# A change to a kernel

A Trainium2 kernel in Tile. Each change is traced through the code before it is run; then its result is given, and at the end why.

## The inputs

From the reference program:

~~~python
D_MODEL = 1024
BATCH = 1
SEQ = 1024
DEPTH = 2
HEAD_DIM = 64
HEADS_MLA = 4
HEADS_DIL = 8
HEADS_DSA = 4
D_MIX = (HEADS_MLA + HEADS_DIL + HEADS_DSA) * HEAD_DIM
Q_LORA = 256
KV_LORA = 128
MLA_NOPE = 64
MLA_ROPE = 32
MLA_V = HEAD_DIM
DIL_PAIRS = ((128, 1), (512, 4), (2048, 16))
IDX_HEADS = 8
IDX_DIM = 32
DSA_TOPK = 256
D_FF = 2816
CONV_WIDTH = 3
ROPE_THETA = 500000.0
ROT_FRAC = 4
BLOCK = 128
NORM_EPS = 1e-6
DIL_PAD = 16 * BLOCK
IN_SPLITS = (Q_LORA, KV_LORA, MLA_ROPE,
             3 * HEADS_DIL * HEAD_DIM,
             3 * HEADS_DSA * HEAD_DIM,
             IDX_HEADS * IDX_DIM, IDX_DIM, IDX_HEADS)
N_IN = sum(IN_SPLITS)
kernel_name = "hybrid_mla_dilated_dsa_convffn"
_drawn_inputs = setup_inputs
def setup_inputs(seed: int = 0) -> dict:
    key = jax.random.key(seed)
    ks = jax.random.split(key, 16)
    f32 = jnp.float32
    def nrm(k, shape, scale):
        return jax.random.normal(k, shape, f32) * scale
    def gain(k, shape):
        return 1.0 + 0.02 * jax.random.normal(k, shape, f32)
    L = DEPTH
    return {
        "x": nrm(ks[0], (BATCH, SEQ, D_MODEL), 1.0),
        "g_attn": gain(ks[1], (L, D_MODEL)),
        "w_in": nrm(ks[2], (L, D_MODEL, N_IN), D_MODEL ** -0.5),
        "g_q_lat": gain(ks[3], (L, Q_LORA)),
        "w_uq": nrm(ks[4], (L, Q_LORA, HEADS_MLA * (MLA_NOPE + MLA_ROPE)), Q_LORA ** -0.5),
        "g_kv_lat": gain(ks[5], (L, KV_LORA)),
        "w_ukv": nrm(ks[6], (L, KV_LORA, HEADS_MLA * (MLA_NOPE + MLA_V)), KV_LORA ** -0.5),
        "w_o": nrm(ks[7], (L, D_MIX, D_MODEL), D_MIX ** -0.5),
        "g_ffn": gain(ks[8], (L, D_MODEL)),
        "w_up": nrm(ks[9], (L, D_MODEL, 2 * D_FF), D_MODEL ** -0.5),
        "conv_w": nrm(ks[10], (L, CONV_WIDTH, 2 * D_FF), CONV_WIDTH ** -0.5),
        "conv_b": nrm(ks[11], (L, 2 * D_FF), 0.01),
        "w_down": nrm(ks[12], (L, D_FF, D_MODEL), D_FF ** -0.5),
        "g_final": gain(ks[13], (D_MODEL,)),
    }
def setup_inputs(seed=0):
    import zlib
    import numpy as np
    out = dict(_drawn_inputs(seed))
    spreads = {}
    factors = {'g_attn': 4.487, 'g_q_lat': 8.0, 'g_kv_lat': 8.0, 'conv_b': 5.083, 'g_final': 2.743}
    for name, (base, spread) in spreads.items():
        noise = np.random.default_rng([zlib.crc32(name.encode()), seed]).standard_normal(out[name].shape)
        drawn = base * np.exp(spread * noise) if base else spread * noise
        out[name] = __import__('jax').numpy.asarray(drawn.astype(out[name].dtype))
    for name, factor in factors.items():
        out[name] = (out[name] * factor).astype(out[name].dtype)
    return out
~~~

## The kernel

This version passes the check below. Parts that the changes do not touch are left out, as marked.

~~~python
from contextlib import ExitStack
import numpy as np
import concourse.bass as bass
import concourse.tile as tile
from concourse import mybir
from concourse.masks import make_identity
F32 = mybir.dt.float32
F32R = mybir.dt.float32r
BF16 = mybir.dt.bfloat16
I32 = mybir.dt.int32
I8 = mybir.dt.int8
I16 = mybir.dt.int16
AF = mybir.ActivationFunctionType
ALU = mybir.AluOpType
DEPTH = 2
S = 1024
D = 1024
P = 128
NT = S // P
KD = D // P
FF = 2816
NFF = FF // P
NEG = -3.0e38
TOPK = 256
EPS = 1e-6
PP, AP, AA = ("pool", "pool"), ("act", "pool"), ("act", "alt")
WAE, WBE, UE = AP, AP, AP
WCE = (AA, PP, AA, PP, AP, PP)
FE = ("pool", "pool")
LE = ('dve', 'dve')
LW = ('pool', 'pool')
TOP = 143
PTS = [[(f"pt{i}{e}", 1, (i + 1) / 2) for i in range(8)] for e in range(2)]
at = lambda tag, *places: [(o, (tag, 1, 4)) for o in places]
LAYS = [(125.5, *[(f"sc{i}", 1, (i + 1) / 2) for i in range(2, 8)])]
# ... lines 36 to 38 left out
LAYM = [(0, ("QA0", 1, 4), ("QB0", 1, 4), ("KS0", 1, 4), ("otmp", 1, 2), PTS[0][0], PTS[0][1], PTS[0][2], PTS[0][3], ("caus", 1, 4),
        ("VS", 1, 4), PTS[0][4], PTS[0][5], PTS[0][6], PTS[0][7], ("ph", 2, 2), ("pl", 2, 2), ("mix", 2, 2), ("KL", 1, 4))]
LAY2 = [(0, ("QA0", 1, 4), ("QB0", 1, 4), ("KS0", 1, 4), ("kx", 1, 4), ("qx", 1, 4), ("dil", 1, 4), ("VS", 2, 4), ("ph", 3, 2),
        ("pl", 3, 2), ("otmp", 1, 2), PTS[1][0], PTS[1][1], PTS[1][2], PTS[1][3], ("mix", 2, 2)), (56, PTS[0][7], PTS[0][1],
        PTS[0][2], PTS[0][3], PTS[0][4], PTS[0][6], PTS[0][0], ("KS1", 1, 4), PTS[0][5]), (93.5, PTS[1][5], PTS[1][6], PTS[1][7],
        ("QA1", 1, 4), ("QB1", 1, 4), ("VS", 1, 4), PTS[1][4], ("caus", 1, 1))]
at2 = lambda tag, *places: [(o, (tag, 1, 2)) for o in places]
LAY3 = [*at("wo", 78, 82, 20, 12, 16, 0, 70, 8, 66, 4, 102, 106, 123, 127, 24, 28), *at2("wu", 56, 58, 60, 62, 64), *at("wp", 139, 0), *at("wq", 110, 66),
        *at("T3", 74, 86, 119, 131), *at("T1", 102, 106, 123, 127), *at("T2", 16, 20, 24, 28), *at("f1", 8, 70), *at("f2", 12, 4),
        *at("f4", 78, 82), *at("g1", 66), *at("act", 0, 4, 8), *at("wd", 66, 70, 78), *at("Y", 12, 82), *at("wr", 110, 139), *at("actl", 16, 20, 24, 28),
        *at("wdl", 102, 106, 123, 127), *at("wde", 86, 119, 131, 110), *at("gl", 74), *at("x", 32, 135, 36, 40, 44, 48, 52, 114), *at("t4", 90, 94, 98), *at("y",
        90, 94, 98), *at("gbc", 110), (118, ("cw", 1, 0.6875))]
CA = ('vector', 'vector', 'vector', 'vector')
CW = ('gpsimd', 'vector', 'vector', 'gpsimd')
HPD = 200
HPU = 0
B0 = dict(a=(0, 1, 2, 3, 4, 5), t="a", big=(6,))
B1 = {'a': (0, 1), 'm': (6, 2), 't': 'm', 'r': (3, 4, 5), 'q': (7,)}
BC = dict(a=(0, 1), r=(5, 2, 6, 3, 4), t="r", q=(7,))
BM = dict(a=(0, 1), at=(2, 7, 6), pr="at", s=(4, 3), o=(5,))
# ... lines 59 to 62 left out
HP = 120
HPN = 15
HPA = 500
HPH = 6
HP2 = 1000
NATT = 4
SW = 5
FIN = (10, 11)
M0 = 12
STEPS = (3, 6)
TC3 = 5
LAG = (2, 1)
PLAIN = 2
ORDL = (1, 6, 5, 2, 7, 3, 4)
ORD = (1, 6, 5, 2, 7, 4, 3)
QH = (6, 2, 0, 0, 4, 0)
ACT_TK = (7, 3, 2)
WBE = ('pool', 'pool')
def r32(ap):
    return ap.bitcast(F32)
class View:
    def __init__(self, tc, cut, top, *runs):
        slots, self.ring, self.n = {}, {}, {}
        for o, *tags in runs:
            for tag, n, kb in tags:
                for _ in range(n):
                    slots[o] = kb
                    self.ring.setdefault(tag, []).append(o)
                    o += kb
        self.ctx, self.pools = {"left": ExitStack(), "right": ExitStack()}, {}
        def slot(o, side, kb):
            pool = tc.tile_pool(name=f"at{int(o * 256)}", bufs=1, side=side, reuse_waits="tile")
            self.pools[o] = self.ctx[side].enter_context(pool), int(kb * 256)
# ... lines 96 to 101 left out
    def tile(self, shape, dtype, name=None, tag=None):
        ring, k = self.ring[tag], self.n.get(tag, 0)
        self.n[tag] = k + 1
        pool, w = self.pools[ring[k % len(ring)]]
        n = int(np.prod(shape[1:]))
        t = pool.tile([shape[0], n], dtype, name=name or tag, tag="s", padded_shape=[P, 2 * w if dtype == BF16 else w])
        if len(shape) > 2:
            d = "abcd"[:len(shape) - 1]
            t = t.rearrange(f"p ({' '.join(d)}) -> p {' '.join(d)}", **dict(zip(d, shape[1:])))
        return t
    def close(self, *sides):
        for side in sides or ("left", "right"):
            self.ctx[side].close()
class Trunk:
    def __init__(self, ctx, tc, a):
        self.ctx, self.tc, self.nc, self.a = ctx, tc, tc.nc, a
        pool = lambda *x, **k: ctx.enter_context(tc.tile_pool(*x, **k))
        self.cons = pool(name="cons", bufs=1)
        self.main = pool(name="main", bufs=1)
        self.small = pool(name="small", bufs=1)
        self.psum = pool(name="psum", bufs=1, space=bass.MemoryType.PSUM).tile([P, 4096], F32, name="psum")
        self.dram = pool(name="dram", bufs=1, space=bass.MemoryType.DRAM)
        nc = self.nc
        self.ident = self.cons.tile([P, P], F32, name="ident")
        make_identity(nc, self.ident)
        self.one = self.cons.tile([P, 1], F32, name="one")
        nc.vector.memset(self.one, 1.0)
        self.mone = self.cons.tile([P, 1], F32, name="mone")
        nc.vector.memset(self.mone, -1.0)
        self.mhalf = self.cons.tile([P, 2], F32, name="mhalf")
        nc.vector.memset(self.mhalf, -0.5)
    def banks(self, **uses):
        self.ring = {}
        for u, b in uses.items():
            self.ring[u] = self.ring[b] if isinstance(b, str) else [b, 0]
    def bank(self, use, n=512):
        r = self.ring[use]
        k = r[0][r[1] % len(r[0])]
        r[1] += 1
        return self.psum[:, k * 512:k * 512 + n]
    def acc(self):
        return self.bank("a")
    def tr(self):
        return self.bank("t")
    def big(self):
        return self.bank("big", 1024)
    def sm(self, n=1, dt=F32, name="sm"):
        return self.small.tile([P, n], dt, name=name, tag=f"{name}{n}", bufs=6)
    def rstd(self, ss, n, dims):
        nc = self.nc
        ms = self.sm(n, name="ms")
        for c in range(n):
            nc.vector.tensor_scalar(ms[:, c:c + 1], ss[:, c:c + 1], 1.0 / dims[c], EPS,
                                    op0=ALU.mult, op1=ALU.add)
        rs = self.sm(n, name="rs")
        nc.gpsimd.tensor_tensor(rs, ms, self.mhalf[:, :n], op=ALU.pow)
        return rs
    def split(self, hi, lo, src, he, le):
        nc = self.nc
        if he == "act":
            nc.scalar.activation(hi, src, AF.Copy)
        elif he == "dve":
            nc.vector.tensor_copy(hi, src)
        else:
            nc.gpsimd.tensor_scalar(hi, src, 1.0, 0.0, op0=ALU.mult, op1=ALU.add)
        (nc.vector if le == "dve" else nc.gpsimd).tensor_tensor(lo, src, r32(hi), op=ALU.subtract)
    def rope(self, z, t, heads, width, off, half, tabs, pool, eng="vector"):
        nc = self.nc
# ... lines 170 to 174 left out
        ta = pool.tile(sh, F32, name="rope_a", tag="ra")
        tb = pool.tile(sh, F32, name="rope_b", tag="rb")
# ... lines 177 to 180 left out
    def hT_tile(self, hT, half, kg, part):
        key = (half, kg, part)
        if key not in hT:
            hT[key] = self.main.tile([P, 4, 512], F32R, name=f"hT{half}{kg}{part}", tag="hT", bufs=8)
        return hT[key]
    def norm_tile(self, xt, t, gbc, pool, hT, inplace=False):
        nc = self.nc
        xn = xt if inplace else pool.tile([P, D], F32, name="nrm", tag="t4")
# ... lines 189 to 195 left out
        for kg in range(2):
            ps = self.tr()
            for k in range(4):
                nc.tensor.transpose(ps[:, k * P:(k + 1) * P], xn[:, (kg * 4 + k) * P:(kg * 4 + k + 1) * P], self.ident)
            hi = self.hT_tile(hT, half, kg, 0)[:, :, c * P:(c + 1) * P]
            lo = self.hT_tile(hT, half, kg, 1)[:, :, c * P:(c + 1) * P]
            ps3 = ps.rearrange("p (k n) -> p k n", k=4)
            nc.scalar.activation(hi, ps3, AF.Copy)
            nc.vector.tensor_tensor(lo, ps3, r32(hi), op=ALU.subtract)
    def gain(self, src, pool, tag="gbc"):
        g = pool.tile([P, D], F32, name="gbc", tag=tag)
        self.nc.sync.dma_start(g, bass.AP(tensor=src.tensor, offset=src.offset, ap=[[0, P], [1, D]]))
        return g
    def load_split_in(self, l, segs, pool, engines, slot):
# ... lines 210 to 213 left out
        for kk in range(4):
            raw = self.main.tile([P, 2, 512], F32, name="raw", tag="raw", bufs=3)
            o = 0
            for a, b in segs:
                nc.sync.dma_start(raw[:, :, o:o + b - a], src[:, 2 * kk:2 * kk + 2, a:b])
                o += b - a
            he, le = engines
            wi.append(pool.tile([P, 2, 2, 384], F32R, name="wi", tag=f"w{slot}"))
            self.split(wi[kk][:, 0, :, :w], wi[kk][:, 1, :, :w], raw[:, :, :w], he,
                       ('dve', 'pool')[kk % 2] if le == "alt" else le)
        return wi, w
    def in_proj(self, hT, wc, t, after=None):
# ... lines 226 to 228 left out
        ps = self.acc()
        n = 0
        for k in range(KD):
            kg, kk = divmod(k, 4)
            hh = hT[half, kg, 0][:, kk, c * P:(c + 1) * P]
            hl = hT[half, kg, 1][:, kk, c * P:(c + 1) * P]
            hi, lo = wi[k // 2][:, 0, k % 2, :w], wi[k // 2][:, 1, k % 2, :w]
            for l_, r_ in ((hh, hi), (hh, lo), (hl, hi)):
                mm = nc.tensor.matmul(ps[:, :w], l_, r_, start=(n == 0), stop=(n == 3 * KD - 1))
                if n == M0 and after is not None:
                    self.tc.add_manual_dep(mm.ins, after.ins.name, mybir.DependencyInfo(
                        mybir.DependencyClass.Sync, mybir.DependencyReason.DATA), reason="pace")
                n += 1
        return ps
    def indexer(self, zi, sc, pool, causal_diag):
        nc = self.nc
        ki = pool.tile([P, S], F32R, name="ki", tag="ki")
        kx = pool.tile([P, NT, 2, 2, 32], F32R, name="kx", tag="t4")
        kin = zi[:, :, None, 256:288].to_broadcast([P, NT, 2, 32])
        nc.vector.tensor_copy(kx[:, :, :, 0], kin)
        nc.vector.tensor_tensor(kx[:, :, :, 1], kin, r32(kx[:, :, :, 0]), op=ALU.subtract)
        kx = r32(kx).rearrange("p t a b c -> p t (a b c)")
        for g in range(2):
            ps = self.tr()
            for c in range(4):
                nc.tensor.transpose(ps[:, c * P:(c + 1) * P], kx[:, 4 * g + c], self.ident)
            nc.scalar.activation(ki[:, g * 512:(g + 1) * 512], ps, AF.Copy)
        yield
        wi = self.small.tile([P, NT, 8], F32, name="wi", tag="wi", bufs=1)
        nc.vector.tensor_scalar(wi, zi[:, :, 288:296], 1.0 / 16.0, None, op0=ALU.mult)
        def qprep(h):
            qi = pool.tile([P, 768], F32R, name="qi", tag="qi")
            qx = pool.tile([P, NT - 2, 2, 2, 32], F32R, name="qx", tag="t4")
            qin = zi[:, 2:, None, 32 * h:32 * h + 32].to_broadcast([P, NT - 2, 2, 32])
            nc.vector.tensor_copy(qx[:, :, 0], qin)
            nc.gpsimd.tensor_tensor(qx[:, :, 1], qin, r32(qx[:, :, 0]), op=ALU.subtract)
            qx = r32(qx).rearrange("p t a b c -> p t (a b c)")
            for g in range(2):
                ps = self.bank("q")
                for c in range(3):
                    nc.tensor.transpose(ps[:, c * P:(c + 1) * P], qx[:, 3 * g + c], self.ident)
                nc.scalar.activation(qi[:, g * 384:(g + 1) * 384], ps[:, :384], AF.Copy)
            return qi
        qn = qprep(0)
        yield
        for h in range(8):
            qi, qn = qn, qprep(h + 1) if h < 7 else None
            yield
            for i in range(2, NT):
                wd = (i + 1) * P
                r = pool.tile([P, S], F32, name="relu", tag="t4")
                for n0 in range(0, wd, 512):
                    n1 = min(wd, n0 + 512)
                    ps = self.bank("r")
                    nc.tensor.matmul(ps[:, :n1 - n0], qi[:, (i - 2) * P:(i - 1) * P], ki[:, n0:n1], start=True, stop=True)
                    nc.scalar.activation(r[:, n0:n1], ps[:, :n1 - n0], AF.Relu)
                w = wi[:, i, h:h + 1]
# ... lines 286 to 293 left out
        st = lambda name, n, dt: self.small.tile([P, n], dt, name=name, tag=name, bufs=1)
# ... lines 295 to 305 left out
        def count(src, junk, out, thr, op):
            nc.vector.tensor_scalar(junk, src, thr, None, op0=op, op1=ALU.add, accum_out=out)
        cut, o, pack = {}, 2048, None
        for i in (*ve, None):
            wd = (i + 1) * P if i else (max(ve) + 1) * P
            if o + wd > 2048:
                pack, o = pool.tile([P, 2048], BF16, name="cut", tag="tk"), 0
# ... lines 313 to 318 left out
        for bit in range(31, -1, -1):
            w = -1.0 if bit == 31 else float(1 << bit)
            nxt = 1 << (bit - 1) if bit else 0
            for c in range(max(na, nv)):
                if c < na:
                    junk = self.main.tile([P, S], I8, name="junka", tag="junka", bufs=1)
# ... lines 325 to 337 left out
        nt_ = self.small.tile([P, NT, 8], F32, name="nt", tag="wi", bufs=1)[:, 0]
        def select(i):
            wd = (i + 1) * P
            sg, e = (pool.tile([P, S], F32, name="tk", tag="tk") for _ in range(2))
# ... lines 342 to 354 left out
        for c, i in enumerate(va):
            wd = (i + 1) * P
            t_ = ca[:, c:c + 1].bitcast(F32)
            b = pool.tile([P, S], F32, name="tk", tag="tk")
# ... lines 359 to 368 left out
    def mla_tile(self, t, ps, kpe, up, pool, outs):
# ... lines 370 to 372 left out
        cn = pool.tile([P, 384], F32, name="cn", tag="cn")
# ... lines 374 to 380 left out
        for k in range(3):
            nc.tensor.transpose(pt[:, k * P:(k + 1) * P], cn[:, k * P:(k + 1) * P], self.ident)
        ch = pool.tile([P, 384], F32R, name="ch", tag="ch")
        cl = pool.tile([P, 384], F32R, name="cl", tag="cl")
        nc.scalar.activation(ch, pt[:, :384], AF.Copy)
        nc.vector.tensor_tensor(cl, pt[:, :384], r32(ch), op=ALU.subtract)
        yield
        q = self.bank("m")
        n = 0
        for k in range(2):
            hh, hl = ch[:, k * P:(k + 1) * P], cl[:, k * P:(k + 1) * P]
            for l_, r_ in ((hh, uqh), (hh, uql), (hl, uqh)):
                nc.tensor.matmul(q[:, :384], l_, r_[:, k], start=(n == 0), stop=(n == 5))
                n += 1
        st = pool.tile([P, 4, P], F32, name="qst", tag="zst")
# ... lines 396 to 401 left out
        for n, (l_, r_) in enumerate(((hh, ukh), (hh, ukl), (hl, ukh))):
            nc.tensor.matmul(kv, l_, r_, start=(n == 0), stop=(n == 2))
        kv4 = kv.rearrange("p (h e) -> p h e", h=4)
        st = pool.tile([P, 4, P], F32, name="kst", tag="zst")
# ... lines 406 to 409 left out
        st = pool.tile([P, 4, 64], F32, name="vst", tag="zst")
        nc.scalar.activation(st, kv4[:, :, 64:], AF.Copy)
        nc.sync.dma_start(outs[2][:, t], st)
    def attn_prep(self, H, pool):
        nc = self.nc
        q, k = H["load"]()
        new = lambda tag: pool.tile([P, S], F32R, name=tag, tag=f"{tag}{H['par']}")
        QA, QB, KS = new("QA"), new("QB"), new("KS")
        if H["mla"]:
            KL = H["low"]()
            H["ops"] = ((QA, KS), (QA, KL), (QB, KS))
        else:
            H["ops"] = ((QA, KS), (QA, QB))
            sides = []
            for z, tag in ((k, "kx"), (q, "qx")):
                zx = pool.tile([P, NT, 2, 64], F32R, name=tag, tag=tag)
                self.split(zx[:, :, 0], zx[:, :, 1], z, "pool", "pool")
                sides.append(r32(zx).rearrange("p t a b -> p t (a b)"))
            k, q = sides
        yield
        for g in range(2):
            cs = slice(g * 512, (g + 1) * 512)
            ps = self.bank("pr")
            for c in range(4):
                nc.tensor.transpose(ps[:, c * P:(c + 1) * P], k[:, 4 * g + c], self.ident)
            nc.scalar.activation(KS[:, cs], ps, AF.Copy)
            if H["mla"]:
                nc.vector.tensor_tensor(KL[:64, cs], ps[:64], r32(KS[:64, cs]), op=ALU.subtract)
            else:
                for o in (0, 64):
                    nc.sync.dma_start(r32(QB[64 - o:P - o, cs]), r32(KS[o:o + 64, cs]))
            yield
            ps = self.bank("pr")
            for c in range(4):
                nc.tensor.transpose(ps[:, c * P:(c + 1) * P], q[:, 4 * g + c], self.ident)
            nc.scalar.activation(QA[:, cs], ps, AF.Copy)
            if H["mla"]:
                nc.vector.tensor_tensor(QB[:, cs], ps, r32(QA[:, cs]), op=ALU.subtract)
            yield
    def attn_prep_v(self, H, pool):
        nc = self.nc
        v = H["loadv"]()
        VS = pool.tile([P, NT, P], F32R, name="VS", tag="VS")
        nc.gpsimd.tensor_scalar(VS[:, :, 0:64], v, 1.0, 0.0, op0=ALU.mult, op1=ALU.add)
        nc.gpsimd.tensor_tensor(VS[:, :, 64:], v, r32(VS[:, :, 0:64]), op=ALU.subtract)
        H["vs"] = VS
        yield
    def attn_scores(self, H, g, pool):
        nc = self.nc
        for i in range(4 * g, 4 * g + 4):
            wd = (i + 1) * P
            qs = slice(i * P, (i + 1) * P)
            pt = pool.tile([P, wd], F32, name=f"pt{i}", tag=f"pt{i}{H['par']}")
            nm = -NEG
            for n0 in range(0, wd, 512):
# ... lines 465 to 467 left out
                for o, (q, k) in enumerate(H["ops"]):
                    nc.tensor.matmul(ps[:, :w_], q[:, qs], k[:, n0:n1], start=o == 0, stop=o == len(H["ops"]) - 1)
                prev, nm = nm, self.sm(1, name="nm")
                nc.vector.tensor_tensor_reduce(pt[:, n0:n1], ps[:, :w_], H["mask"](i)[:, n0:n1], op0=ALU.add, op1=ALU.min,
# ... lines 472 to 475 left out
            if i % 2:
                nc.vector.reciprocal(rl, ls)
                for e, p_ in ((0, H["pt"][i - 1]), (1, pt)):
                    nc.gpsimd.tensor_scalar(p_, p_, rl[:, e:e + 1], 0.0, op0=ALU.mult, op1=ALU.add)
            H["pt"][i] = pt
            yield
    def attn_values(self, H, g, pool):
        nc = self.nc
        VS = H["vs"]
# ... lines 485 to 487 left out
        for j in range(nj):
# ... lines 489 to 491 left out
            for i in range(i0, 4 * g + 4):
                nc.tensor.transpose(ps[:, (i - 4 * g) * P:(i - 4 * g + 1) * P], Pt[i][:, j * P:(j + 1) * P], self.ident)
            ph = pool.tile([P, 512], F32R, name="ph", tag="ph")
            pl = pool.tile([P, 512], F32R, name="pl", tag="pl")
            nc.scalar.activation(ph[:, off:], ps[:, off:], AF.Copy)
            nc.vector.tensor_tensor(pl[:, off:], ps[:, off:], r32(ph[:, off:]), op=ALU.subtract)
            if g == 0 and not H["mla"]:
                vh, vl = VS[:, j, :64], VS[:, j, 64:]
                for m, (l_, r_) in enumerate(((vh, ph), (vl, ph), (vh, pl))):
                    nc.tensor.matmul(o[:64, off:], l_, r_[:, off:], start=(j + m == 0), stop=(j == nj - 1 and m == 2))
            else:
                nc.tensor.matmul(o[:, off:], VS[:, j], ph[:, off:], start=(j == 0), stop=False)
                nc.tensor.matmul(o[:, off:], VS[:, j], pl[:, off:], start=False, stop=(j == nj - 1))
            yield
        if g == 0 and not H["mla"]:
            nc.scalar.activation(mix[g][pb:pb + 64], o[:64], AF.Copy)
        else:
            tmp = pool.tile([64, 512], F32, name="otmp", tag="otmp")
# ... lines 510 to 514 left out
    def layer(self, l, hT):
        nc, tc, a = self.nc, self.tc, self.a
        zD = {}
        for c in range(6):
            zD[c] = self.dram.tile([P, NT, 384], F32, name=f"z{l}_{c}")
        qD = self.dram.tile([P, NT, 4, P], F32, name=f"q{l}")
        kD = self.dram.tile([P, NT, 4, P], F32, name=f"k{l}")
        vD = self.dram.tile([P, NT, 4, 64], F32, name=f"v{l}")
        mD = self.dram.tile([P, 2, 2, 512], F32, name=f"m{l}")
        scv = View(tc, 0, TOP, *LAYS)
        sc = {i: scv.tile([P, (i + 1) * P], F32, tag=f"sc{i}") for i in range(2, NT)}
        pool = View(tc, 56, LAYS[0][0], *LAY1)
        self.banks(**B0)
        self.rt = pool.tile([P, NT, 56], F32, tag="rt")
        if l:
            nc.sync.dma_start(self.rt, a["rope"].rearrange("(t p) c -> p t c", p=P))
        if l == 0:
            x0 = {}
            def xload(t):
                x0[t] = pool.tile([P, D], F32, name="x0", tag="t4")
                nc.sync.dma_start(x0[t], a["x"][t * P:(t + 1) * P, :])
# ... lines 536 to 540 left out
        zi = pool.tile([P, NT, 328], F32, name="zi", tag="zi")
        def proj_a(t):
            ps = self.in_proj(hT, wA, t)
            z = zi[:, t]
            nc.scalar.activation(z, ps[:, :328], AF.Copy)
            self.rope(z[:, 0:288].rearrange("p (h e) -> p h e", h=9), t, 9, 32, 0, 4, 48, pool)
            self.rope(z[:, 296:328].rearrange("p (h e) -> p h e", h=1), t, 1, 32, 0, 16, 0, pool)
# ... lines 548 to 557 left out
        diag = self.main.tile([P, P], F32, name="diag", tag="junka", bufs=1)
        nc.sync.dma_start(diag, a["causal"][:, S - P:S])
        nc.vector.tensor_scalar(diag, diag, -1.0 / 3.0, None, op0=ALU.mult)
        uraw = self.main.tile([P, 2, 512], F32, name="raw", tag="raw", bufs=3)
        nc.sync.dma_start(uraw[:, :, :384], a["w_uq"][l].rearrange("(k p) n -> p k n", p=P))
        uqh = pool.tile([P, 2, 384], F32R, name="uqh", tag="uqh")
        uql = pool.tile([P, 2, 384], F32R, name="uql", tag="uql")
        self.split(uqh, uql, uraw[:, :, :384], *UE)
        kraw = self.main.tile([P, 2, 512], F32, name="raw", tag="raw", bufs=3)
        nc.sync.dma_start(kraw[:, 0], a["w_ukv"][l])
        ukh = pool.tile([P, 512], F32R, name="ukh", tag="ukh")
        ukl = pool.tile([P, 512], F32R, name="ukl", tag="ukl")
        self.split(ukh, ukl, kraw[:, 0], *UE)
        gq = pool.tile([P, 256], F32, name="gq", tag="gq")
        gkv = pool.tile([P, 128], F32, name="gkv", tag="gkv")
        for g, s, n in ((gq, a["g_q_lat"][l], 256), (gkv, a["g_kv_lat"][l], 128)):
            nc.sync.dma_start(g, bass.AP(tensor=s.tensor, offset=s.offset, ap=[[0, P], [1, n]]))
        self.scored = False
        bg = self.indexer(zi, sc, pool, diag)
        def step(n):
            for _ in range(n):
                with tc.high_priority(0):
                    next(bg, None)
        caus, low = {}, {}
        mixh = {}
        def klow():
            if not low:
                low[0] = sv.tile([P, S], F32R, name="KL", tag="KL")
                nc.gpsimd.memset(r32(low[0][64:]), 0.0)
            return low[0]
        def mload(c):
            z = self.main.tile([P, NT, P], F32, name="zm", tag="raw", bufs=3)
            nc.sync.dma_start(z, c)
            return z
        def vload(c):
            z = self.main.tile([P, NT, 64], F32, name="zv", tag="raw", bufs=3)
            nc.sync.dma_start(z, c)
            return z
        def mstrip(i):
            if not caus:
                caus[0] = sv.tile([P, S], F32, tag="caus")
                nc.sync.dma_start(caus[0], a["causal"])
            return caus[0][:, S - (i + 1) * P:]
        heads = []
        for h in range(4):
            def getmix(h=h):
                if h % 2 == 0 and "mix" not in heads[h]:
                    heads[h]["m"] = heads[h + 1]["m"] = [sv.tile([P, 512], F32, tag="mix") for _ in range(2)]
                    heads[h]["mix"] = 1
                return heads[h]["m"]
            heads.append({"mla": True, "par": 0, "pb": 64 * (h % 2), "mask": mstrip, "pt": {}, "getmix": getmix, "low": klow,
                          "load": lambda h=h: (mload(qD[:, :, h]), mload(kD[:, :, h])),
                          "loadv": lambda h=h: vload(vD[:, :, h])})
        def prop(*gens):
            st = [[0.0, 1.0 / m, g_] for m, g_ in gens]
            while st:
                e = min(st, key=lambda e_: e_[0] + e_[1] / 2)
                if next(e[2], 0) == 0:
                    st.remove(e)
                else:
                    yield
                e[0] += e[1]
        def mla_heads():
# ... lines 621 to 623 left out
            for h in range(4):
                H, N = heads[h], heads[h + 1] if h < 3 else None
# ... lines 626 to 635 left out
        def fin(kb, mix):
            kg, kk = divmod(kb, 4)
            for g in range(2):
                hi = self.hT_tile(mixh, g, kg, 0)[:, kk]
                lo = self.hT_tile(mixh, g, kg, 1)[:, kk]
                self.split(hi, lo, mix[g], FE[g], "pool")
        rot = (6, 6, 4, 0, 6, 2)
        cols = [416 + 384 * i for i in range(4)] + [1952, 2336]
        load_c = lambda c: self.load_split_in(l, [(cols[c], cols[c] + 384)], pool, WCE[c], c % 2)
        wc = load_c(0)
        mla = []
        self.evac = None
        for t in range(NT + 2):
            if t < NT:
                mla.append(self.mla_tile(t, self.in_proj(hT, wB, t, self.evac), zi[:, t, 296:328], (uqh, uql, ukh, ukl, gq, gkv),
                                         pool, (qD, kD, vD)))
            with tc.high_priority(HP):
                for g in mla[max(0, t - 2):t + 1][::-1]:
                    next(g, None)
            step(STEPS[0])
        ah = mla_heads()
        self.banks(**BC)
        for c in range(6):
            wn = load_c(c + 1) if c < 5 else None
            for t in range(NT):
                ps = self.in_proj(hT, wc, t)
                with tc.high_priority(HP):
                    st = pool.tile([P, 6, 64], F32, name="zst", tag="zst")
# ... lines 664 to 690 left out
        caus2 = pool.tile([P, 256], F32, name="caus", tag="caus")
        nc.sync.dma_start(caus2, a["causal"][:, S - 256:])
        dil = pool.tile([P, S], F32, name="dil", tag="dil")
        nc.sync.dma_start(dil, a["dilmask"])
        def zload(col, name):
            c, o = divmod(col, 384)
            z = self.main.tile([P, NT, P], F32, name=name, tag="raw", bufs=3)
            nc.sync.dma_start(z, zD[c][:, :, o:o + P])
            return z
        for kb in range(2, 8):
            pair = {}
            def load(e, pair=pair, kb=kb):
                base, n, hp = (0, 4, kb - 2) if kb < 6 else (1536, 2, kb - 6)
                if e == 0:
                    pair["q"], pair["k"], pair["v"] = (zload(base + (i * n + hp) * P, f"z{i}") for i in range(3))
                return tuple(pair[i][:, :, 64 * e:64 * e + 64] for i in "qk")
            def getmix(pair=pair):
                if "mix" not in pair:
                    pair["mix"] = [pool.tile([P, 512], F32, name="mix", tag="mix") for _ in range(2)]
                return pair["mix"]
# ... lines 711 to 714 left out
            for e in range(2):
                heads.append({"mla": False, "par": e, "pb": 64 * e, "mask": mf, "pt": {}, "getmix": getmix,
                              "load": lambda load=load, e=e: load(e),
                              "loadv": lambda pair=pair, e=e: pair["v"][:, :, 64 * e:64 * e + 64],
                              "fin": lambda pair=pair, kb=kb: fin(kb, pair["mix"])})
        n = len(heads)
        def chain(*items):
            items = [i for i in items if i]
            def gen():
                for i in items:
                    yield from i[1]
            return (sum(i[0] for i in items), gen()) if items else None
        SC = lambda h, g: (4, self.attn_scores(heads[h], g, pool)) if h < n else None
        VA = lambda h, g: (4 * g + 5, self.attn_values(heads[h], g, pool)) if 0 <= h < n else None
        PR = lambda h: chain((5, self.attn_prep(heads[h], pool)), (1, self.attn_prep_v(heads[h], pool))) if h < n else None
        def go(*items):
            for _ in prop(*[i for i in items if i]):
                pass
# ... lines 733 to 735 left out
        for h in range(4, n):
            if h == SW:
                self.banks(**B2)
            if h in FIN:
                kb = FIN.index(h)
                z = self.main.tile([P, 2, 512], F32, name="zm", tag="raw", bufs=3)
# ... lines 742 to 748 left out
    def ffn(self, l, mixh, xprev, xspill, hT_next):
# ... lines 750 to 752 left out
        def raw_w(src):
            raw = self.main.tile([P, 2, 512], F32, name="raw", tag="raw", bufs=3)
            raw = raw.rearrange("p a b -> p (a b)")
            nc.sync.dma_start(raw if len(src.shape) == 2 else raw.rearrange("p (k n) -> p k n", n=P), src)
            return raw
        def split_rows(src, tag, le):
            raw = raw_w(src)
            hi, lo = (pool.tile([P, D], F32R, tag=tag) for _ in range(2))
            self.split(hi, lo, raw, "act", le)
            return hi, lo
        wow = [split_rows(a["w_o"][l, k * P:(k + 1) * P, :], "wo", "dve" if k % 2 else "pool") for k in range(KD)]
        craw = pool.tile([44, 4, P], F32, name="craw", tag="t4")
        nc.sync.dma_start(craw[:, 0:3], a["conv_w"][l].rearrange("j (c p) -> c j p", p=P))
        nc.sync.dma_start(craw[:, 3], a["conv_b"][l].rearrange("(c p) -> c p", p=P))
        cps = self.tr()
        for j in range(4):
            nc.tensor.transpose(cps[:, j * 44:(j + 1) * 44], craw[:, j], self.ident[:44, :44])
        cw = pool.tile([P, 4, 44], F32, name="cw", tag="cw")
        nc.vector.tensor_copy(cw.rearrange("p a b -> p (a b)"), cps[:, :176])
        gbc = self.gain(a["g_ffn"][l], pool)
        x, hT, T = [], mixh, {}
        B = lambda k, h: [hT[1 - h, k, part] for part in range(2)]
        def t_tile(i):
            if i == 4:
                T[i] = [[self.main.tile([P, 4, 512], F32R, name="t4", tag="hT", bufs=8)] for _ in range(2)]
            else:
                T[i] = [[pool.tile([P, 2, 512], F32R, tag=f"T{i}") for _ in range(2)] for _ in range(2)]
        def t_split(i, j, f):
            hi, lo = (p_[j] if len(p_) > 1 else p_[0][:, 2 * j:2 * j + 2] for p_ in T[i])
            self.split(hi, lo, f, "act", "pool")
        def combine(i, j):
            b = lambda k, h, part: r32(B(k, h)[part][:, 2 * j:2 * j + 2])
            v = nc.vector.tensor_tensor
            f = T["f", i, j] = pool.tile([P, 2, 512], F32, name="f", tag=f"f{i}" if i != 3 else "t4")
            if i % 2:
                x_, y_ = ((0, 1), (0, 0)) if i == 1 else ((1, 1), (0, 1))
                g = pool.tile([P, 2, 512], F32, name="g", tag=f"g{i}" if i != 3 else "t4")
                v(f, b(*x_, 0), b(*y_, 0), op=ALU.subtract)
                v(g, b(*x_, 1), b(*y_, 1), op=ALU.subtract)
                v(f, f, g, op=ALU.add)
            else:
                h = 1 if i == 2 else 0
                v(f, b(1, h, 0), T["f", i - 1 if i == 2 else 2, j], op=ALU.subtract)
                v(f, f, b(1, h, 1), op=ALU.add)
            if i < 4:
                if j == 0:
                    t_tile(i)
                t_split(i, j, f)
        def norm(t):
            with tc.high_priority(HPN):
                self.norm_tile(x[t], t, gbc, pool, hT)
        for t in range(NT):
            half, c = divmod(t, 4)
            xt = pool.tile([P, D], F32, name=f"x{t}", tag="x")
            nc.sync.dma_start(xt, xprev[t])
            for n in range(2):
                ps = self.acc()
                i = 0
                for k in range(KD):
# ... lines 812 to 815 left out
                    for l_, r_ in ((mh, wh), (mh, wl), (ml, wh)):
                        nc.tensor.matmul(ps, l_, r_, start=(i == 0), stop=(i == 3 * KD - 1))
                        i += 1
                xs = xt[:, n * 512:(n + 1) * 512]
                nc.vector.tensor_tensor(xs, ps, xs, op=ALU.add)
            x.append(xt)
            if t >= 1:
                norm(t - 1)
# ... lines 824 to 831 left out
        def w_split(src, tag="wu"):
            if tag != "wu":
                t_ = pool.tile([P, 2, 4, P], F32R, name="wu", tag=tag)
                self.split(t_[:, 0], t_[:, 1], src.rearrange("p (k n) -> p k n", n=P), "act", "pool")
                return t_[:, :, :2], t_[:, :, 2:]
            w = [pool.tile([P, 2, 2, P], F32R, name="wu", tag=tag) for _ in range(2)]
            for t_, half in zip(w, (src[:, :256], src[:, 256:])):
              with tc.high_priority(HPU):
                self.split(t_[:, 0], t_[:, 1], half.rearrange("p (k n) -> p k n", n=P), "act", "pool")
            return w
        def product(ps, w, b, start, resume=False, stop=True):
            blk = lambda part, k: b[part][k] if isinstance(b[part], list) else b[part][:, k]
            i = 0
            for k in range(4):
                hh, hl = blk(0, k), blk(1, k)
                wh, wl = (w[k // 2][:, part, k % 2] for part in range(2))
                for l_, r_ in ((wh, hh), (wh, hl), (wl, hh)):
                    nc.tensor.matmul(ps, l_, r_, start=(start and i == 0), stop=(stop and i == 11),
                                     skip_group_check=resume)
                    i += 1
        TB = lambda i: [[t_[:, k] for t_ in part for k in range(t_.shape[1])] for part in T[i]]
        def ups(p_):
            rg, ru = (raw_w(up_src[:, :, ch * P:(ch + 1) * P]) for ch in (p_, NFF + p_))
            a11, a12, a21, a22 = rg[:, :512], rg[:, 512:], ru[:, :512], ru[:, 512:]
            gu, uu = [pool.tile([P, S], F32, name=n, tag="y") for n in ("gu", "uu")][::1 - p_ % 2 * 2]
            c11, c12, c21, c22 = gu[:, 512:], gu[:, :512], uu[:, 512:], uu[:, :512]
            v = nc.vector.tensor_tensor
            if p_ < PLAIN:
                w = {}
                for h, i in ((1, 0), (1, 1), (0, 0), (0, 1)) if p_ == 0 else ((1, 0), (0, 0), (1, 1), (0, 1)):
                    if i not in w:
                        w[i] = [w_split(a_, ("wp", "wq")[p_] if i else "wu") for a_ in ((a21, a22) if i else (a11, a12))]
                    ps = self.bank("u")
                    for k in range(2):
                        product(ps, w[i][k], B(k, h), k == 0, stop=(k == 1))
                    nc.scalar.activation(((c11, c12), (c21, c22))[i][h], ps, AF.Copy)
                if p_ == PLAIN - 1:
                    t_tile(4)
                    for j in range(2):
                        t_split(4, j, T["f", 4, j])
                return gu, uu
            pa, pb, pc = (self.bank("u") for _ in range(3))
            for m in ORDL if p_ == NFF - 1 else ORD:
                if m == 1:
                    product(pa, w_split(a11), B(0, 0), True)
                    nc.scalar.activation(c21, pa, AF.Copy)
                    v(a21, a21, a22, op=ALU.add)
                    v(a11, a21, a11, op=ALU.subtract)
                elif m == 2:
                    product(pa, w_split(a12), B(1, 0), False, True)
                    nc.scalar.activation(c11, pa, AF.Copy)
                    v(a12, a12, a11, op=ALU.subtract)
                elif m == 3:
                    product(pc, w_split(a12), B(1, 1), False, True)
                    v(c12, pc, c12, op=ALU.add)
                elif m == 4:
                    product(pb, w_split(a22), TB(4), False, True)
                    v(c21, pb, c21, op=ALU.add)
                elif m == 5:
                    product(pc, w_split(a21), TB(1), True)
                    v(c22, pc, c21, op=ALU.add)
                elif m == 6:
                    product(pb, w_split(a11), TB(2), True)
                    v(c12, pb, c21, op=ALU.add)
                else:
                    v(a11, a22, a11, op=ALU.subtract)
                    product(pb, w_split(a11), TB(3), False, True)
                    v(c22, pb, c22, op=ALU.add)
            return gu, uu
        def conv(y, u, ch, a_, b_):
            nc.scalar.activation(y, u[:, a_:b_], AF.Identity, bias=cw[:, 3, ch:ch + 1], scale=cw[:, 2, ch:ch + 1])
            for d in (1, 2):
                o = max(a_, d)
                nc.vector.scalar_tensor_tensor(y[:, o - a_:], u[:, o - d:b_ - d], cw[:, 2 - d, ch:ch + 1], y[:, o - a_:],
                                               op0=ALU.mult, op1=ALU.add)
        last = None
# ... lines 908 to 926 left out
        def channels(p_):
            u = ups(p_)
            yg, y = (pool.tile([P, S], F32, name=n, tag=tag) for n, tag in (("yg", "y"), ("yu", "Y")))
            for a_, b_ in ((0, 512), (512, S)):
                pg, pu = self.bank("y"), self.bank("y")
                conv(pg, u[0], p_, a_, b_)
                nc.scalar.activation(yg[:, a_:b_], pg, AF.Silu)
                conv(pu, u[1], NFF + p_, a_, b_)
                nc.vector.tensor_tensor(y[:, a_:b_], yg[:, a_:b_], pu, op=ALU.mult)
            return y
        def down7(p_):
# ... lines 938 to 940 left out
            def prep(m, l_, r_):
                ops[m] = []
                for src, tag in ((l_, "act"), (r_, "wd")):
                    t_ = pool.tile([P, 2, 512], F32R, tag=tag)
                    with tc.high_priority(HPD):
                        self.split(t_[:, 0], t_[:, 1], src, "act", "pool")
                    ops[m].append(t_)
            def mul(ps, m, t, *to, start=True, stop=True):
                l_, r_ = ops[m]
                for i, (a_, b_) in enumerate(((0, 0), (0, 1), (1, 0))):
                    nc.tensor.matmul(ps, l_[:, a_, t * P:(t + 1) * P], r_[:, b_], start=(start and i == 0), stop=i == 2,
                                     skip_group_check=not start)
                for i, j in to:
                    xs = x[4 * i + t][:, 512 * j:512 * j + 512]
                    nc.vector.tensor_tensor(xs, ps, xs, op=ALU.add)
            wraw = []
            for i in range(2):
                wraw.append(pool.tile([P, D], F32, name="wr", tag="wr"))
                nc.sync.dma_start(wraw[i], a["w_down"][l, (p_ + i) * P:(p_ + i + 1) * P, :])
            (b11, b12), (b21, b22) = map(halves, wraw)
            y0 = yield
            a11, a21 = halves(y0)
            comb(CA[0], a21, a11, a21, op=ALU.subtract)
            comb(CW[0], b12, b22, b12, op=ALU.subtract)
            prep(7, a21, b12)
            y1 = yield
            a12, a22 = halves(y1)
            prep(2, a12, b21)
            comb(CA[1], a21, a22, a21, op=ALU.subtract)
            comb(CW[1], b12, b11, b12, op=ALU.add)
            comb(CW[2], b21, b21, b12, op=ALU.subtract)
            prep(4, a22, b21)
            for t in range(4):
                pa, pb = self.acc(), self.acc()
# ... lines 975 to 977 left out
            yield
            prep(1, a11, b11)
            prep(6, a21, b12)
            comb(CA[2], a22, a21, a11, op=ALU.add)
            comb(CW[3], b11, b22, b12, op=ALU.subtract)
            prep(5, a22, b11)
            comb(CA[3], a12, a12, a21, op=ALU.subtract)
            for tt in range(0, 4, 2):
                ps = [self.acc() for _ in range(2)]
# ... lines 987 to 989 left out
            yield
            prep(3, a12, b22)
            for t in range(4):
                mul(self.acc(), 3, t, (0, 1))
            yield
        def down(parts, t):
            for n in range(2):
                ps = self.acc()
                i = 0
                for act, (wh, wl) in parts:
                    ah, al = act(t)
                    ns = slice(n * 512, (n + 1) * 512)
                    for l_, r_ in ((ah, wh), (ah, wl), (al, wh)):
                        nc.tensor.matmul(ps, l_, r_[:, ns], start=(i == 0), stop=(i == 3 * len(parts) - 1))
                        i += 1
                xs = x[t][:, n * 512:(n + 1) * 512]
                nc.vector.tensor_tensor(xs, ps, xs, op=ALU.add)
        yD = self.dram.tile([P, 2, S], F32, name=f"y{l}")
        for p_ in range(2):
            nc.sync.dma_start(yD[:, p_], channels(p_))
        for p_ in range(2, NFF - 2, 2):
            d = down7(p_)
            next(d)
            d.send(channels(p_))
            d.send(channels(p_ + 1))
            if p_ < NFF - 4:
                for _ in d:
                    pass
        parts = []
        for p_ in (NFF - 2, NFF - 1):
            y = channels(p_)
            act = [pool.tile([P, S], F32R, tag="actl") for _ in range(2)]
            for a_, b_ in ((0, 512), (512, S)) if p_ == NFF - 1 else ((0, S),):
                self.split(*(t_[:, a_:b_] for t_ in act), y[:, a_:b_], "act", LE[p_ - NFF])
            parts.append(act)
        for _ in d:
            pass
# ... lines 1027 to 1030 left out
        def early(t):
            raw = pool.tile([P, 2, P], F32, name="ye", tag="wu")
            nc.sync.dma_start(raw, yD[:, :, t * P:(t + 1) * P])
            hl = pool.tile([P, 2, 2, P], F32R, name="yhl", tag="wu")
            self.split(hl[:, 0], hl[:, 1], raw, "act", "pool")
            return [(lambda t, i=i: (hl[:, 0, i], hl[:, 1, i]), wd0[i]) for i in range(2)]
# ... lines 1037 to 1050 left out
    def run(self):
        nc, tc, a = self.nc, self.tc, self.a
        hT = {}
        xprev = [a["x"][t * P:(t + 1) * P, :] for t in range(NT)]
        for l in range(DEPTH):
            xspill = [self.dram.tile([P, D], F32, name=f"xs{l}_{t}") for t in range(NT)] if l < DEPTH - 1 else None
            mixh = self.layer(l, hT)
            hT = {}
            self.ffn(l, mixh, xprev, xspill, hT)
            xprev = xspill
# ... lines 1061 to 1074 left out
_INS = ["x", "g_attn", "w_in", "g_q_lat", "w_uq", "g_kv_lat", "w_ukv", "w_o", "g_ffn", "w_up", "conv_w", "conv_b",
        "w_down", "g_final"]
def body(tc, **a):
    with ExitStack() as ctx:
        Trunk(ctx, tc, a).run()
def kernel(**inputs):
# ... lines 1081 to 1087 left out
    for n, v in host.items():
        arrays[f"in_{n}_dram"] = v
        aps[n] = nc.dram_tensor(f"in_{n}_dram", v.shape, mybir.dt.from_np(v.dtype), kind="ExternalInput").ap()
    aps["out"] = nc.dram_tensor("out_0_dram", (S, D), F32, kind="ExternalOutput").ap()
# ... lines 1092 to 1096 left out
~~~

## The check

Each version is built for the chip and then run in the instruction-level simulator with its race detector on. The run must end, and the outputs must be finite and agree with the reference within bounds. A version can fail by a data race, a semaphore race, a deadlock, NaN or inf, wrong values, a read of memory that it has not written, or a refusal by the build. The simulator fills memory that was never written with NaN and refuses most reads of bytes that still belong to an earlier tile. Tile gives a tile its slot at its first write; tiles of one tag take their slots in the order in which the code first writes them, while other ready work may be reordered; a deadlock over slots is found when the kernel is built.

## Change 1, to the kernel above

~~~diff
--- before.py
+++ after.py
@@ -72,7 +72,7 @@
 STEPS = (3, 6)
 TC3 = 5
 LAG = (2, 1)
-PLAIN = 2
+PLAIN = 3
 ORDL = (1, 6, 5, 2, 7, 3, 4)
 ORD = (1, 6, 5, 2, 7, 4, 3)
 QH = (6, 2, 0, 0, 4, 0)
@@ -860,7 +860,7 @@
                 w = {}
                 for h, i in ((1, 0), (1, 1), (0, 0), (0, 1)) if p_ == 0 else ((1, 0), (0, 0), (1, 1), (0, 1)):
                     if i not in w:
-                        w[i] = [w_split(a_, ("wp", "wq")[p_] if i else "wu") for a_ in ((a21, a22) if i else (a11, a12))]
+                        w[i] = [w_split(a_, ("wp", "wq")[p_ % 2] if i else "wu") for a_ in ((a21, a22) if i else (a11, a12))]
                     ps = self.bank("u")
                     for k in range(2):
                         product(ps, w[i][k], B(k, h), k == 0, stop=(k == 1))
~~~

### Trace

1. The diff, hunk by hunk.
 - `PLAIN = 2` becomes 3. In `ups`, `p_ == 2` now takes the plain branch, and `t_tile(4)` with its `t_split` calls moves from `p_ == 1` to `p_ == 2`. This touches tags wu, wp, hT (T4), f4, y and bank use "u".
 - `("wp", "wq")[p_]` becomes `[p_ % 2]`. For `p_ == 2` the index is 0, so the tag is wp.

2. Indexing and operands: is anything out of range or illegal? With `p_ == 2` the old index would have overrun the pair; `% 2` gives "wp". The products read `B(k, h)` for all four blocks with `start` on k=0 and `stop` on k=1, the same 24-matmul group as for `p_` 0 and 1. The copies fill both halves of gu and uu. `[::1 - p_ % 2 * 2]` for 2 leaves the order unchanged, so c12, c11, c22, c21 land in the same places. The arithmetic is sound.

3. T4 placement: does it overwrite something still read? `t_tile(4)` writes tag "hT", bufs=8, in main. The eight live tiles are the norm output; the two oldest are expected to be `hT[0,0,0]` and `hT[0,0,1]`, which is `B(0, 1)`. The fast branch uses `B(0,0)`, `B(1,0)`, `B(1,1)` only. After the move, T4 comes after the plain products of `p_ == 2`, so B(0,1) is no longer needed. Its contents come from `T["f", 4, j]`, now held one trip longer.

4. Which slots does wp take at `p_ == 2`? `View.tile` uses `ring[k % len(ring)]`, and each offset is its own pool with bufs=1 and tag "s". The ring is `at("wp", 139, 0)`. Trip 0 calls `w_split` twice for i=1: k=0 at 139, k=1 at 0. Trip 1 uses wq at 110 and 66. Trip 2 calls it twice more: k=2 at 139, k=3 at 0.

5. Who else lives at 139? `at("wr", 110, 139)`. The main loop for `p_ = 2` runs `d = down7(p_)`, `next(d)`, then `d.send(channels(p_))`. `next(d)` runs to `y0 = yield`, so both wr tiles are created and their `dma_start` traced before `channels(2)`: wraw[0] at 110, wraw[1] at 139. In the slot at 139 the order is therefore wp (trip 0), wr[1], wp (trip 2).

6. When is wr[1] released? It holds b21 and b22. Readers include `prep(2, a12, b21)`, `prep(4, a22, b21)` and, last, `prep(3, a12, b22)`, all traced after `y0` and `y1` arrive. Could these run without y0? The b22 split reads no activation, but it writes a wd tile. The ring wd is 66, 70, 78: prep 7, 2, 4 take the three, and prep 1 needs 66 back. That needs the matmuls of product 7, whose left operand is the split of `a21` from y0. prep 3 is the seventh wd tile, so it waits behind these too.

7. Closing the loop: y0 is the result of `channels(2)`, whose conv reads uu, copied from products with `w[1]`, whose first half is the wp tile at 139. That tile waits for wr[1]; wr[1] waits for prep 3; prep 3 waits for product 7; product 7 waits for y0; y0 waits for that wp tile. No scheduling order breaks this, since the slot order follows the code's order of first writes. In the old code `p_ == 2` used only wu here.

8. The moved f4 read: f4 is at 78, 82 and Y at 12, 82. Trip 1's Y takes 82, so it now waits for f4's second tile, whose last read is `t_split(4, 1)` in `ups(2)`. That waits for T4's hT slots and so for the trip 2 products. Their copies need y slots 90 and 94, held by trip 1's gu and uu until its convs end; the second conv into `pu` may wait on the Y multiply. The "y" bank list is left out, so this second cycle is only likely; it is not needed for the verdict.

9. Remaining left-out lines of down7 (938 to 940, 975 to 977, 987 to 989) hold helpers and some `mul` calls; `prep(3, a12, b22)` and the wr creation are printed, so the cycle stands without them. The values would be right if the kernel ran; the certain fault is the slot cycle at 139, found while the kernel is built. The forecast is a deadlock.

Verdict before the run: it deadlocks (chance of passing: 3 in 100).

### Result

The version deadlocked.

~~~text
DeadlockException: Deadlock detected!
Tile gbc_13915 (needed by I-13916, InstDMACopy from kernel.py::207) is waiting for a slot of tag 's' of pool 'at18944' (bufs=1); all of that tag's slots are held by T3_8642.
Tile wu_9216 (needed by I-9217, InstActivation from kernel.py::162) is waiting for a slot of tag 's' of pool 'at35584' (bufs=1); all of that tag's slots are held by wr_9146.
Tile t4_9272 (needed by I-9274, InstActivation from kernel.py::162) is waiting for a slot of tag 'hT' of pool 'main' (bufs=8); all of that tag's slots are held by hT000_5723, hT001_5724, hT010_6695, hT011_6696, hT100_5727, hT101_5728, hT110_6699, hT111_6700.
Tile raw_9627 (needed by I-9628, InstDMACopy from kernel.py::756) is waiting for a slot of tag 'raw' (without tag= or offset=, a tile's tag is its name) of pool 'main' (bufs=3); all of that tag's slots are held by raw_9150, raw_9304, raw_9306.
Tile wu_9351 (needed by I-9354, InstActivation from kernel.py::162) is waiting for a slot of tag 's' of pool 'at15360' (bufs=1); all of that tag's slots are held by wu_9310.
Tile wr_9623 (needed by I-9624, InstDMACopy from kernel.py::959) is waiting for a slot of tag 's' of pool 'at28160' (bufs=1); all of that tag's slots are held by wr_9144.
Tile yu_9126 (needed by I-9134, InstTensorTensor from kernel.py::935) is waiting for a slot of tag 's' of pool 'at20992' (bufs=1); all of that tag's slots are held by f_8854.
Tile wd_9531 (needed by I-9532, InstActivation from kernel.py::162) is waiting for a slot of tag 's' of pool 'at16896' (bufs=1); all of that tag's slots are held by wd_9301.
Tile wd_9537 (needed by I-9538, InstActivation from kernel.py::162) is waiting for a slot of tag 's' of pool 'at17920' (bufs=1); all of that tag's slots are held by wd_9468.
Tile gu_9152 (needed by I-9190, InstActivation from kernel.py::867) is waiting for a slot of tag 's' of pool 'at23040' (bufs=1); all of that tag's slots are held by gu_9005.
[cut]
~~~

## Trying a fix

Steps 4 to 7 found the cycle: wu_9216 needs at35584, offset 139, held by wr_9146. Step 8's second likely cycle matches yu_9126 at at20992, offset 82, held by f_8854, and gu_9152 at at23040. Trip 2 needs weights off 139; trip 1's Y must avoid 82. The message is cut.

~~~diff
--- before.py
+++ after.py
@@ -46,5 +46,5 @@
 LAY3 = [*at("wo", 78, 82, 20, 12, 16, 0, 70, 8, 66, 4, 102, 106, 123, 127, 24, 28), *at2("wu", 56, 58, 60, 62, 64), *at("wp", 139, 0), *at("wq", 110, 66),
         *at("T3", 74, 86, 119, 131), *at("T1", 102, 106, 123, 127), *at("T2", 16, 20, 24, 28), *at("f1", 8, 70), *at("f2", 12, 4),
-        *at("f4", 78, 82), *at("g1", 66), *at("act", 0, 4, 8), *at("wd", 66, 70, 78), *at("Y", 12, 82), *at("wr", 110, 139), *at("actl", 16, 20, 24, 28),
+        *at("f4", 78, 82), *at("g1", 66), *at("act", 0, 4, 8), *at("wd", 66, 70, 78), *at("Y", 12, 12, *(12, 82) * 10), *at("wr", 110, 139), *at("actl", 16, 20, 24, 28),
         *at("wdl", 102, 106, 123, 127), *at("wde", 86, 119, 131, 110), *at("gl", 74), *at("x", 32, 135, 36, 40, 44, 48, 52, 114), *at("t4", 90, 94, 98), *at("y",
         90, 94, 98), *at("gbc", 110), (118, ("cw", 1, 0.6875))]
@@ -861,5 +861,5 @@
                 for h, i in ((1, 0), (1, 1), (0, 0), (0, 1)) if p_ == 0 else ((1, 0), (0, 0), (1, 1), (0, 1)):
                     if i not in w:
-                        w[i] = [w_split(a_, ("wp", "wq")[p_ % 2] if i else "wu") for a_ in ((a21, a22) if i else (a11, a12))]
+                        w[i] = [w_split(a_, ("wp", "wq", "wu")[p_] if i else "wu") for a_ in ((a21, a22) if i else (a11, a12))]
                     ps = self.bank("u")
                     for k in range(2):
~~~

Trip 2 finishes both products with its first four wu tiles before it writes the next four, so the five-slot ring can turn. Trip 1's Y takes 12 after trip 0's store and no longer waits for f4; trips 2 to 21 keep their Y places. No offset is added, so the space total stands. The risk is a left-out use of PLAIN, Y or these slots, or another cycle that the cut message hid. Chance of passing: 84 in 100.

The patched version passed the check.

The build now finds slots in order, so the cycle at 139 is cured; the patched version was not run on a chip. `PLAIN = 3` stays, and trip 2 gives up wp for the five wu slots. The try's "trip 1's Y must avoid 82" rests on left-out banks and is false: T4 needs only the third product, which can run before any copy of trip 2. No run tested the Y hunk alone; it makes trip 1's Y wait for trip 0's store.

## Why change 1 failed

The rule, from the check's text and the `View` code, is that each offset is one slot and goes to its tiles in the order of their first writes. Before the change `ups(2)` took the fast branch, whose splits use only wu, so the wr tile followed wp at 139 and no later wp waited for it. The f4 reads also lay in `ups(1)`, traced before the second Y tile.

On a chip. The build stops while the instructions are being ordered, so no program exists and nothing reaches a chip.

The trace in hindsight. Steps 5 to 7 decided it: slot 139 goes to wp, then wr, then wp. Recounted: 139 × 256 is 35584, two products make 24 matmuls, and prep 3 is the seventh of 7, 2, 4, 1, 6, 5, 3.

One link in step 8 does not hold, the one from T4 to the copies of trip 2. T4 needs only the third product, the last to read hT000 and hT001. That product can run before any copy of trip 2, since `pa`, `pb` and `pc` of the fast branch need at least three "u" banks. What it lacked was the wp tile, and the waits at 82, hT and 90 can all follow from that.

In the patched version the third product takes its weights from wu, whose earlier tiles are free after the second product. By this count the second hunk alone would suffice. The run does not settle it, because the first hunk moved trip 1's Y to 12 in the same try.

Step 3's guess that T4 follows hT000 and hT001 fits the list of holders. Step 9's claim that the values would be right is borne out for the three plain trips by the patched version, which passed with `PLAIN = 3`.

To carry over. When a change makes one more loop trip use a tag whose fixed offsets are shared with other tags, list every tile at that offset in code order. Check that the tile before it can be released without the new one's result.
